# A change to a kernel

A Trainium2 kernel in raw Bass. Each change is traced through the code before it is run; then its result is given, and at the end why.

## The inputs

From the reference program:

~~~python
D_MODEL = 2048
BATCH = 1
SEQ = 512
DEPTH = 1
HEAD_DIM = 64
N_Q_HEADS = 16
N_KV_HEADS = 2
GROUP = N_Q_HEADS // N_KV_HEADS
WINDOW = 128
BLOCK = 128
ROT_DIM = HEAD_DIM // 4
ROPE_THETA = 500000.0
Q_W = N_Q_HEADS * HEAD_DIM
KV_W = N_KV_HEADS * HEAD_DIM
SSM_W = D_MODEL // 2
SSM_GC = 16
SSM_G = SSM_W // SSM_GC
SSM_P = 64
D_FF = 4 * D_MODEL
MIX_W = Q_W + SSM_W
IN_W = Q_W + 2 * KV_W + SSM_W + 2 * D_MODEL
EPS = 1e-6
kernel_name = "hybrid_swa_sink_s5_gated_block"
_drawn_inputs = setup_inputs
def setup_inputs(seed: int = 0) -> dict:
    key = jax.random.key(seed)
    ks = jax.random.split(key, 24)
    f32 = jnp.float32
    nrm = lambda k, shp, s: jax.random.normal(k, shp, f32) * s
    x = jax.random.normal(ks[0], (BATCH, SEQ, D_MODEL), f32)
    gain = lambda k: 1.0 + nrm(k, (DEPTH, D_MODEL), 0.02)
    n_idx = jnp.arange(SSM_P, dtype=f32)
    lam_re = -0.5 + nrm(ks[9], (DEPTH, SSM_G, SSM_P), 0.01)
    lam_im = jnp.pi * n_idx[None, None, :] + nrm(ks[10], (DEPTH, SSM_G, SSM_P), 0.01)
    log_dt = jax.random.uniform(ks[11], (DEPTH, SSM_G), f32, math.log(1e-3), math.log(1e-1))
    return {
        "x": x,
        "norm_mix_pre": gain(ks[1]),
        "norm_mix_post": gain(ks[2]),
        "norm_mlp_pre": gain(ks[3]),
        "norm_mlp_post": gain(ks[4]),
        "w_in": nrm(ks[5], (DEPTH, D_MODEL, IN_W), D_MODEL ** -0.5),
        "sinks": nrm(ks[6], (DEPTH, N_Q_HEADS), 0.5),
        "lam_re": lam_re,
        "lam_im": lam_im,
        "log_dt": log_dt,
        "b_re": nrm(ks[12], (DEPTH, SSM_G, SSM_P, SSM_GC), (2 * SSM_GC) ** -0.5),
        "b_im": nrm(ks[13], (DEPTH, SSM_G, SSM_P, SSM_GC), (2 * SSM_GC) ** -0.5),
        "c_re": nrm(ks[14], (DEPTH, SSM_G, SSM_GC, SSM_P), (2 * SSM_P) ** -0.5),
        "c_im": nrm(ks[15], (DEPTH, SSM_G, SSM_GC, SSM_P), (2 * SSM_P) ** -0.5),
        "d_skip": nrm(ks[16], (DEPTH, SSM_G, SSM_GC), 1.0),
        "w_glu": nrm(ks[17], (DEPTH, SSM_W, 2 * SSM_W), SSM_W ** -0.5),
        "w_branch": nrm(ks[18], (DEPTH, MIX_W, D_MODEL), (MIX_W // 2) ** -0.5),
        "w_out": nrm(ks[19], (DEPTH, D_MODEL, D_MODEL), D_MODEL ** -0.5),
        "w_up": nrm(ks[20], (DEPTH, D_MODEL, D_FF), D_MODEL ** -0.5),
        "w_down": nrm(ks[21], (DEPTH, D_FF, D_MODEL), D_FF ** -0.5),
    }
def setup_inputs(seed=0):
    import zlib
    import numpy as np
    out = dict(_drawn_inputs(seed))
    spreads = {}
    factors = {'norm_mix_pre': 2.876,
     'norm_mix_post': 3.72,
     'norm_mlp_pre': 14.307,
     'norm_mlp_post': 52.522,
     'sinks': 6.081,
     'lam_re': 200.0,
     'lam_im': 38.0,
     'log_dt': 39.944,
     'b_re': 52.896,
     'b_im': 52.96,
     'c_re': 52.76,
     'c_im': 53.168}
    for name, (base, spread) in spreads.items():
        noise = np.random.default_rng([zlib.crc32(name.encode()), seed]).standard_normal(out[name].shape)
        drawn = base * np.exp(spread * noise) if base else spread * noise
        out[name] = __import__('jax').numpy.asarray(drawn.astype(out[name].dtype))
    for name, factor in factors.items():
        out[name] = (out[name] * factor).astype(out[name].dtype)
    return out
~~~

## The kernel

This version passes the check below. Parts that the changes do not touch are left out, as marked.

~~~python
from contextlib import ExitStack
import numpy as np
import concourse.bass as bass
from concourse import mybir
F32 = mybir.dt.float32
F32R = mybir.dt.float32r
I32 = mybir.dt.int32
ALU = mybir.AluOpType
ACT = mybir.ActivationFunctionType
AX = mybir.AxisListType.X
P = 128
T = 512
D = 2048
# ... lines 14 to 17 left out
ROT, THETA = 16, 500000.0
EPS = 1e-6
KT = D // P
# ... lines 21 to 29 left out
TT_N = T // P
U_Q, U_U, U_GATE = 0, 20, 36
U_GLU, U_BR, U_OUT, U_UP = 100, 116, 148, 180
# ... lines 33 to 39 stand in the diff
WIN = 192
LOG2E = 1.4426950408889634
# ... lines 42 to 46 left out
class Count:
    def __init__(self, sem):
        self.sem, self.n, self.turn, self.per = sem, 0, None, 0
# ... lines 50 to 52 left out
        self.turn, self.per, self.at = turn, per, self.n
# ... lines 54 to 59 left out
def build(nc, wstream, wdown, xT, x_rows, gains, gain_rows, params, b_rows, b_state, c_pad, consts, cols, out):
    gate_dram = nc.dram_tensor("gate_scratch", [16, P, 2 * T], F32, kind="Internal").ap()
    a_dram = nc.dram_tensor("a_scratch", [N_PAIR, P, 7, 2, 256], F32, kind="Internal").ap()
    x1_dram = nc.dram_tensor("x1_scratch", [TT_N, P, D], F32, kind="Internal").ap()
# ... lines 64 to 66 left out
    def at(name, shape, kib, dt=F32):
        return nc.alloc_sbuf_tensor_at(name, [P] + shape, dt, offset=base + int(kib * 1024))
    RAW = at("w_raw", [RING, 4, 256], 0)
    WH = at("w_hi", [RING, 4, 256], 16, F32R)
    WL = at("w_lo", [RING, 4, 256], 32, F32R)
# ... lines 72 to 106 left out
    CST = [at(f"c_stage{k}", [2, 4, 2, 32], kib) for k, kib in enumerate((188.75, 202.5))]
# ... lines 108 to 126 left out
    HH2F = at("x1_squares_unused", [D], 152)
    JUNK = at("squares_unused", [TT_N, T], 72)
# ... lines 129 to 145 stand in the diff
    RSTD2 = at("rstd_mlp", [T], 202.5)
    G1C = at("gain_row", [T], 204.5)
    SSQ = at("row_square_sums", [TT_N, 4], 206.5)
    ROW = at("row_scalars", [8, TT_N], 206.5625)
    PW = at("powers", [NPOW, 2, ST], 204.5)
    MAG = at("decay_squared", [ST], 206.75)
    GAIN = at("gain", [4, KT], 206.875)
    COLS = at("cols", [32], 207.125)
# ... lines 154 to 158 left out
    RS = at("softmax_sum", [2, 8], 207.5)
    assert 207.5625 * 1024 + base <= nc.sbuf_usable_end
    D_SKIP, SINK, EPS_C = 0, 8, 24
    with ExitStack() as ctx:
        main = ctx.enter_context(nc.psum_tensor("main", [P, 4, T], F32))
        side = ctx.enter_context(nc.psum_tensor("side", [P, 4, T], F32))
        def sem(name):
            return ctx.enter_context(nc.semaphore(name))
        raw_landed = [sem(f"raw_landed{s}") for s in range(RING)]
        hi_ready, lo_ready, unit_done = sem("hi_ready"), sem("lo_ready"), sem("unit_done")
# ... lines 169 to 199 left out
        yh_ready, yl_ready, oah_ready, oal_ready = (
            sem("yh_ready"), sem("yl_ready"), sem("oah_ready"), sem("oal_ready"))
        sig_ready, osh_ready, osl_ready = sem("sig_ready"), sem("osh_ready"), sem("osl_ready")
        ga_landed, gb_landed, br_ready, mh_ready, ml_ready = (
            sem("ga_landed"), sem("gb_landed"), sem("br_ready"), sem("mh_ready"), sem("ml_ready"))
        sq_ready, row_done, row_std, x1_ready, x1_stored = (
            sem("sq_ready"), sem("row_done"), sem("row_std"), sem("x1_ready"), [sem(f"x1_stored{t}") for t in range(TT_N)])
        xr_landed, g1_landed, g3_landed = (
            [sem(f"xr_landed{t}") for t in range(TT_N)], sem("g1_landed"), sem("g3_landed"))
        turned, h2h_ready, h2l_ready, row_mixed = (
            sem("turned"), sem("h2h_ready"), sem("h2l_ready"), sem("row_mixed"))
        x1sq_ready, diag_ready, spread_done, rstd2_ready = (
# ... lines 212 to 223 stand in the diff
            whole = t + 1 if t % 2 == 0 else t + k // 4 + 1
            return whole + 3 * (t // 2)
# ... lines 226 to 249 stand in the diff
        def group_of(slot, first):
            return [slot - first] if 0 <= slot - first < 8 else []
        def window(g):
            return slice(P, 2 * P) if g < 2 else slice(0, WIN)
# ... lines 254 to 263 left out
        def _(sp):
# ... lines 265 to 267 left out
            for k in (2, 3):
                sp.dma_start(XT[:, k], xT[k]).then_inc(x_first[k], 16)
            for n in range(1, RING):
                if n >= 2:
                    sp.wait_ge(*x_pair(n))
                sp.dma_start(RAW[:, n], wstream[n].rearrange("p (k m) -> p k m", k=4)).then_inc(raw_landed[n], 16)
            with sp.Fori(1, N_UNIT // RING) as i:
                for s in range(RING):
                    sp.wait_ge(lo_ready, (i - 1) * RING + s + 1)
# ... lines 277 to 297 stand in the diff
            nc.gpsimd.memset(ONES[:], 1.0).then_inc(ones_set, 1)
# ... lines 299 to 329 left out
            ptt = nc.gpsimd.tensor_tensor
# ... lines 331 to 409 left out
            def load_gain(b):
                pool.dma_start(G1C[:], gain_rows[0:1, b * T:b * T + T].to_broadcast([P, T])).then_inc(g1_landed, 16)
# ... lines 412 to 419 left out
            pool.wait_ge(unit_done, U_OUT + 28)
# ... lines 421 to 471 stand in the diff
                act.wait_ge(raw_landed[s], turns * 16 + 16)
                if not isinstance(n, int) or n >= RING:
                    act.wait_ge(unit_done, n - (RING - 1))
                nc.scalar.activation(WH[:, s], RAW[:, s], ACT.Copy).then_inc(hi_ready, 1)
# ... lines 476 to 739 left out
            act.wait_ge(x1sq_ready, TT_N)
            nc.scalar.activation(ROW[:, 3], ROW[:, 2], ACT.Sqrt, bias=COLS[:, EPS_C:EPS_C + 1],
                                 scale=1.0 / D).then_inc(std_ready, 1)
# ... lines 743 to 745 left out
            nc.scalar.activation(RSTD2[:], side[:, 3], ACT.Copy).then_inc(rstd2_ready, 1)
            for t in range(TT_N):
                act.wait_ge(x1_stored[t], 16)
            def plain_hi(k):
# ... lines 750 to 765 stand in the diff
                    unit(U_UP + 8 * h, j)
                    if h == 1 and j == 0:
                        sums_hi(0)
                    if j in (1, 5):
                        plain_hi(2 * h - 1 + j // 4)
# ... lines 771 to 840 stand in the diff
            def link(ins):
                ins.then_inc(dve_step, 1)
                step.n += 1
                v.wait_ge(dve_step, step.value())
            def link_to(ins, sem_, value):
                ins.then_inc(sem_, 1)
                v.wait_ge(sem_, value)
            tt, stt, ts = nc.vector.tensor_tensor, nc.vector.scalar_tensor_tensor, nc.vector.tensor_scalar
# ... lines 849 to 1344 left out
            def up(k):
                v.wait_ge(unit_done, U_UP + 4 * k + 4)
                x = OPS[:, 0:4].rearrange("p (m h) c -> p m (h c)", m=2)
# ... lines 1348 to 1358 stand in the diff
                    v.wait_ge(std_ready, 2)
                    link(nc.vector.reciprocal(ROW[:, 3], ROW[:, 3]))
                    for t in range(TT_N):
# ... lines 1362 to 1367 left out
            for h in range(1, N_GROUP):
                for j in range(8):
                    unit(U_UP + 8 * h, j)
                    if h == 1 and j == 0:
                        plain_lo(0)
                        sums_lo(0)
                    if j in (1, 5):
                        up(2 * h - 1 + j // 4)
                    if j in (2, 6):
# ... lines 1377 to 1475 stand in the diff
            def product(n, s, banks, m0, xh, xl, k0, first, last, between=None, ready=None, halves=False):
                if halves:
                    pe.wait_ge(first_lo, 1)
                else:
                    pe.wait_ge(lo_ready, n + 1)
                for k in range(4):
                    if halves and k == 2:
                        pe.wait_ge(lo_ready, n + 1)
                    if ready is not None:
                        ready(k)
                    for m in range(2):
                        wh, wl = WH[:, s, k, m * P:m * P + P], WL[:, s, k, m * P:m * P + P]
# ... lines 1488 to 1725 left out
            def half_product(p, j):
                pe.wait_ge(lo_ready, U_UP + j + 1)
                for k in range(4):
                    if k % 2 == 0:
                        pe.wait_ge(h2l_ready, 8 * p + 2 * j + k // 2 + 1)
                    for m in range(2):
                        wh, wl = (w[:, j % 4, k, m * P:m * P + P] for w in (WH, WL))
# ... lines 1733 to 1748 left out
            for h in range(N_GROUP):
                for j in range(4 if h == 0 else 0, 8):
# ... lines 1751 to 1754 left out
                    product(U_UP + 8 * h + j, j % 4, main, 2 * (j // 4), H2H, H2L, 4 * (j % 4), j % 4 == 0, j % 4 == 3)
                    if h == 0 and j == 5:
                        pe.wait_ge(diag_ready, 1)
# ... lines 1758 to 1773 stand in the diff
                for j in range(n):
# ... lines 1775 to 1791 stand in the diff
           for b in blocks for k in range(kts[0], kts[1], 4)]
    return got
def wide_units(w):
    return [w[2 * P * k:2 * P * (k + 1), T * b:T * (b + 1)].reshape(2, P, T).transpose(1, 0, 2).reshape(P, 2 * T)
# ... lines 1796 to 1800 left out
def stream(w_in, w_glu, w_branch, w_out, w_up):
# ... lines 1802 to 1805 left out
    first = units(w_in[:, :q][:, order], in_pairs(4), (0, KT))
# ... lines 1807 to 1816 left out
        g += units(w_up, [(4 * h, 4 * h + 1), (4 * h + 2, 4 * h + 3)], (0, KT))
# ... lines 1818 to 1826 stand in the diff
    half = ROT // 2
    inv = np.float32(THETA) ** (-np.arange(half, dtype=np.float32) * np.float32(2.0) / np.float32(ROT))
    ang = np.arange(T, dtype=np.float32)[None, :] * inv[:, None].astype(np.float32)
# ... lines 1830 to 1840 left out
    return np.concatenate([cos, sin, np.eye(P, dtype=np.float32), rest], axis=1)
# ... lines 1842 to 1863 left out
    one = {k: v[0] for k, v in a.items() if k != "x"}
# ... lines 1865 to 1893 left out
~~~

## The check

Each version is built for the chip and then run in the instruction-level simulator with its race detector on. The run must end, and the outputs must be finite and agree with the reference within bounds. A version can fail by a data race, a semaphore race, a deadlock, NaN or inf, wrong values, a read of memory that it has not written, or a refusal by the build. The simulator fills memory that was never written with NaN and refuses most reads of bytes that still belong to an earlier tile.

## Change 1, to the kernel above

~~~diff
--- before.py
+++ after.py
@@ -33,7 +33,7 @@
 N_GROUP = FF // 512
 N_UNIT = U_UP + 8 * N_GROUP
 N_PAIR = FF // 256
-N_ROUND, N_SET = 8, 128
+N_ROUND, PER, N_SET = 5, 6, 120
 B_GATE, B_GLU, B_BR, B_OUT, B_UP = 9, 25, 33, 49, 53
 B_END = B_UP + N_PAIR
 N_SLOT0 = 24
@@ -129,17 +129,19 @@
     XR = [at(f"x_rows{t}", [D], kib) for t, kib in enumerate((176, 184, 192, 112))]
     OPS = at("a_blocks", [9, 256], 168)
     STG = at("a_blocks_hi_lo", [7, 2, 256], 177, F32R)
-    RAWD = at("wd_raw", [2, 4, T], 0)
-    WHD = at("wd_hi", [2, 4, T], 16, F32R)
-    WLD = at("wd_lo", [2, 4, T], 32, F32R)
+    RAWD = [at(f"wd_raw{k}", [3, T], kib) for k, kib in enumerate((191, 0, 6))]
+    TS = [at(f"wd_sums{k}", [2, T], kib) for k, kib in enumerate((197, 12))]
+    T3 = [at(f"wd_third{k}", [T], kib) for k, kib in enumerate((204.5, 188))]
+    WHD = [at(f"wd_hi{k}", [4, T], kib, F32R) for k, kib in enumerate((16, 24, 64))]
+    WLD = [at(f"wd_lo{k}", [4, T], kib, F32R) for k, kib in enumerate((32, 40, 191))]
     ACC = at("mlp_acc", [2, 7, 2, T], 48)
-    G3 = at("gain_row_last", [D], 104)
-    AF = at("a_first_group", [4, 4, 2, 256], 112)
-    AS = at("a_second_group", [4, 3, 2, 256], 144)
-    TS = at("wd_sums", [5, T], 191)
-    JUNK2 = at("final_squares_unused", [T], 177)
+    AF = [at(f"a_first_group{k}", [4, 2, 256], kib) for k, kib in enumerate((112, 120, 128, 136, 168, 104))]
+    AS = [at(f"a_second_group{k}", [3, 2, 256], kib) for k, kib in enumerate((144, 150, 156, 162, 176, 182))]
+    PLAIN = [at(f"wd_plain{k}", [4, T], kib) for k, kib in enumerate((128, 136, 168, 104))]
+    X1F = [at(f"x1_back{t}", [D], kib) for t, kib in enumerate((144, 152, 160, 176))]
+    G3 = at("gain_row_last", [D], 0)
+    JUNK2 = at("final_squares_unused", [2, T], 8)
     DG = at("rstd_diagonal", [TT_N, P], 192)
-    X1F = at("x1_all", [TT_N, D], 112)
     RSTD = at("rstd", [T], 199)
     IDENT = at("ident", [P], 201)
     ONES = at("ones", [P], 202)
@@ -212,12 +214,13 @@
             sem("x1sq_ready"), sem("diag_ready"), sem("spread_done"), sem("rstd2_ready"))
         a_ready, sums_ready, ops_hi, ops_lo, a_stored = (
             sem("a_ready"), sem("sums_ready"), sem("ops_hi"), sem("ops_lo"), sem("a_stored"))
-        ax_landed, ay_landed = [sem(f"ax_landed{k}") for k in range(4)], [sem(f"ay_landed{k}") for k in range(4)]
-        wd_landed, wd_sum, wd_hi, wd_lo, wd_done = (
-            [sem("wd_landed0"), sem("wd_landed1")], sem("wd_sum"), sem("wd_hi"), sem("wd_lo"), sem("wd_done"))
-        prod_done, prod_read, early_ready = sem("prod_done"), sem("prod_read"), sem("early_ready")
-        block_ready, fsq_ready, scaled, fb_ready, fstd_ready = (
-            sem("block_ready"), sem("fsq_ready"), sem("scaled"), sem("fb_ready"), sem("fstd_ready"))
+        ax_landed, ay_landed = [sem(f"ax_landed{k}") for k in range(PER)], [sem(f"ay_landed{k}") for k in range(PER)]
+        wd_landed, plain_landed = [sem(f"wd_landed{k}") for k in range(3)], [sem(f"plain_landed{k}") for k in range(4)]
+        wd_sum, wd_third, wd_hi, wd_lo, wd_done = (
+            sem("wd_sum"), sem("wd_third"), sem("wd_hi"), sem("wd_lo"), sem("wd_done"))
+        prod_done, prod_read, block_ready = sem("prod_done"), sem("prod_read"), sem("block_ready")
+        tail_done, row_sum, fsq_ready, scaled, fb_ready, fstd_ready = (
+            sem("tail_done"), sem("row_sum"), sem("fsq_ready"), sem("scaled"), sem("fb_ready"), sem("fstd_ready"))
         x1_back, out_ready, out_stored = sem("x1_back"), sem("out_ready"), sem("out_stored")
         dve_step = sem("dve_step")
         def x1_count(t, k):
@@ -226,24 +229,47 @@
         def out_banks(i):
             return main if i % 2 else side
         S11, S12, S21, S22, S4, S5, S7 = range(7)
-        FIRST = ((0, 2, S21), (1, 1, S5), (2, 0, S12), (3, 3, S22))
-        SECOND = ((0, 0, S11), (1, 2, S4), (2, 1, S7))
+        FIRST = ((0, 3, S21), (1, 2, S5), (2, 1, S22), (3, 0, S12))
+        SECOND = ((0, 2, S4), (1, 1, S7), (2, 0, S11))
         def is_first(s):
-            return s // 4 % 2 == 0
+            return s // PER % 2 == 0
         def products_of(s):
             return FIRST if is_first(s) else SECOND
         def first_product(s):
-            return 7 * (s // 8) + (0 if is_first(s) else 4)
+            return 7 * (s // (2 * PER)) + (0 if is_first(s) else 4)
         def prod_banks(k):
             return (side if k % 4 < 2 else main)[:, 2 * (k % 2):2 * (k % 2) + 2]
-        def sums_until(s):
-            return 12 * (s // 8) + (s % 8 + 1 if is_first(s) else 4 + 2 * (s % 4 + 1))
+        def third_of(s):
+            return s // (2 * PER) * PER + s % PER
         def used(s, half):
-            if s % 4 == 3:
+            if s >= N_SET:
+                return wd_done, 4 * N_ROUND * (PER - 1) + 2 * (s - N_SET) + half + 1
+            if s % PER == PER - 1:
                 return prod_done, first_product(s) + (2 if half == 0 else len(products_of(s)))
-            return wd_done, 6 * (s // 4) + 2 * (s % 4) + half + 1
+            return wd_done, 2 * (PER - 1) * (s // PER) + 2 * (s % PER) + half + 1
         def weights_of(s):
             return slice(0, 3) if is_first(s) else slice(1, 4)
+        def set_buffer(s):
+            return (s % 2, s % 2, s % 2, s % 2, 2, 0)[max(0, s - N_SET + 2)] if s >= N_SET else s % 2
+        def pair_sums(s):
+            return TS[s % 2], RAWD[s % 3], RAWD[s % 3][:, slice(1, 3) if is_first(s) else slice(0, 2)]
+        def set_part(s, half):
+            if s >= N_SET:
+                return PLAIN[s - N_SET][:, 2 * half:2 * half + 2]
+            if half == (1 if is_first(s) else 0):
+                return TS[s % 2][:]
+            return RAWD[s % 3][:, 1:3] if is_first(s) else T3[third_of(s) % 2][:].unsqueeze(1)
+        def part_ops(s, half):
+            return slice(2 * half, 2 * half + (1 if half and s < N_SET and not is_first(s) else 2))
+        N_PROD = 14 * N_ROUND
+        def plain_banks(t):
+            return (main if t < 2 else side)[:, t % 2:t % 2 + 3:2]
+        def last_rows(t):
+            return ACC[:, 1, 2 * (t // 2):2 * (t // 2) + 2, t % 2]
+        def first_rows(t):
+            return ACC[:, 0, 2 * (t // 2):2 * (t // 2) + 2, t % 2]
+        def scaled_rows(t):
+            return ACC[:, 1, 4 + t] if t < TT_N - 1 else ACC[:, 0, 6]
         block = ctx.enter_context(nc.Block())
         def x_pair(r):
             return x_landed[r % 4], 16 if r <= 5 else 32
@@ -277,21 +303,41 @@
                     sp.dma_start(RAW[:, s], wstream[i * RING + s].rearrange("p (k m) -> p k m", k=4)
                                  ).then_inc(raw_landed[s], 16)
             for s in range(N_SET):
-                if s < 2:
-                    sp.wait_ge(lo_ready, N_UNIT - 2 + 2 * s)
+                if s == 0:
+                    sp.wait_ge(lo_ready, N_UNIT - 4)
+                elif s < 3:
+                    sp.wait_ge(lo_ready, N_UNIT - 3 + s)
                 else:
-                    sp.wait_ge(wd_sum, sums_until(s - 2))
-                    if is_first(s - 2):
-                        sp.wait_ge(wd_lo, 2 * s - 3)
-                sp.dma_start(RAWD[:, s % 2, weights_of(s)], wdown[s // 8, s % 4][:, weights_of(s)]
-                             ).then_inc(wd_landed[s % 2], 16)
+                    sp.wait_ge(wd_sum, s - 2)
+                    if is_first(s - 3):
+                        sp.wait_ge(wd_lo, 2 * s - 5)
+                    else:
+                        sp.wait_ge(wd_third, third_of(s - 3) + 1)
+                if s == PER:
+                    sp.wait_ge(a_stored, 16 * N_PAIR)
+                    sp.wait_ge(unit_done, N_UNIT)
+                    for kk in (4, 5):
+                        sp.dma_start(AF[kk][:], a_dram[kk][:, 0:4]).then_inc(ax_landed[kk], 16)
+                        sp.dma_start(AS[kk][:], a_dram[kk][:, 4:7]).then_inc(ay_landed[kk], 16)
+                sp.dma_start(RAWD[s % 3][:], wdown[s // (2 * PER) % 2, s // (4 * PER) * PER + s % PER][:, weights_of(s)]
+                             ).then_inc(wd_landed[s % 3], 16)
+            sp.wait_ge(prod_done, N_PROD - 3)
+            for s in range(4):
+                sp.dma_start(PLAIN[s][:], wdown[s // 2, N_PAIR - 2 + s % 2]).then_inc(plain_landed[s], 16)
+            sp.wait_ge(prod_done, N_PROD)
+            sp.dma_start(G3[:], gain_rows[1:2].to_broadcast([P, D])).then_inc(g3_landed, 16)
+            for t in range(TT_N):
+                sp.dma_start(X1F[t][:], x1_dram[t]).then_inc(x1_back, 16)
             n = 0
-            for t in (2, 3, 0, 1):
+            for t, parts in enumerate((1, 1, 1, 2)):
                 for cb in range(2):
-                    n += 1
-                    sp.wait_ge(out_ready, n)
-                    sp.dma_start(out[t][:, cb * 1024:cb * 1024 + 1024].rearrange("p (n c) -> p n c", n=2),
-                                 ACC[:, cb, 2 * (t // 2):2 * (t // 2) + 2, t % 2]).then_inc(out_stored, 16)
+                    x = (first_rows, scaled_rows)[cb](t)
+                    for c in range(parts):
+                        n += 1
+                        sp.wait_ge(out_ready, n)
+                        r = slice(c * (2 // parts), (c + 1) * (2 // parts))
+                        sp.dma_start(out[t][:, cb * 1024 + r.start * T:cb * 1024 + r.stop * T].rearrange("p (n c) -> p n c", c=T),
+                                     x[:, r]).then_inc(out_stored, 16)
             sp.wait_ge(out_stored, 16 * n)
         @block.gpsimd
         def _(pool):
@@ -421,51 +467,50 @@
             load_x(3)
             def block_sums(k):
                 pool.wait_ge(a_ready, k + 1)
-                ptt(OPS[:, 4:6], OPS[:, 0:2], OPS[:, 2:4], ALU.add)
-                ptt(OPS[:, 6], OPS[:, 1], OPS[:, 0], ALU.subtract)
-                ptt(OPS[:, 7], OPS[:, 0], OPS[:, 3], ALU.add)
-                ptt(OPS[:, 8], OPS[:, 2], OPS[:, 3], ALU.subtract).then_inc(sums_ready, 1)
+                ptt(OPS[:, 4:6], OPS[:, 1:3], OPS[:, 0:1].to_broadcast([P, 2, 256]), ALU.subtract)
+                ptt(OPS[:, 6], OPS[:, 1], OPS[:, 3], ALU.subtract)
+                ptt(OPS[:, 7:9], OPS[:, 0:3:2], OPS[:, 3:4].to_broadcast([P, 2, 256]), ALU.subtract).then_inc(sums_ready, 1)
+            def store_blocks(k, n):
                 pool.wait_ge(ops_lo, k + 1)
-                pool.dma_start(a_dram[k], STG[:].bitcast(F32)).then_inc(a_stored, 16)
-            def weight_sums(s):
-                b12, b11, b22, b21 = (RAWD[:, s % 2, k] for k in range(4))
-                t0 = 3 * (s % 2)
-                pool.wait_ge(wd_landed[s % 2], 16 * (s // 2 + 1))
-                if s >= 2:
-                    pool.wait_ge(wd_lo, 2 * s - 2)
-                if is_first(s):
-                    ptt(TS[:, t0], b12, b22, ALU.subtract)
-                    ptt(TS[:, t0 + 1], b11, b12, ALU.add).then_inc(wd_sum, 1)
-                else:
-                    ptt(TS[:, t0], b11, b22, ALU.add)
-                    ptt(TS[:, t0 + 1], b21, b11, ALU.subtract).then_inc(wd_sum, 1)
-                    pool.wait_ge(wd_lo, 2 * s)
-                    ptt(TS[:, 2], b21, b22, ALU.add).then_inc(wd_sum, 1)
-            def early(cb, i):
-                pool.wait_ge(prod_read, 7 * (12 + cb) + 7)
+                pool.dma_start(a_dram[k][:, 0:n], STG[:, 0:n].bitcast(F32)).then_inc(a_stored, 16)
+            def third_sum(s):
+                n = third_of(s)
+                pool.wait_ge(wd_landed[s % 3], 16 * (s // 3 + 1))
+                if n >= 2:
+                    last = (n - 2) // PER * 2 * PER + PER + (n - 2) % PER
+                    pool.wait_ge(wd_lo, 2 * last + 2)
+                ptt(T3[n % 2][:], RAWD[s % 3][:, 0], RAWD[s % 3][:, 1], ALU.subtract).then_inc(wd_third, 1)
+            COMBINE = ((S22, S12, ALU.add), (S22, S21, ALU.subtract), (S12, S5, ALU.add), (S22, S11, ALU.add),
+                       (S21, S4, ALU.add), (S11, S4, ALU.add), (S11, S7, ALU.add), (S11, S5, ALU.subtract))
+            def combine(cb, i):
+                o, y, op = COMBINE[i]
                 x = ACC[:, cb]
-                o, y = ((S22, S11), (S11, S4), (S11, S7))[i]
+                pool.wait_ge(prod_read, 7 * (2 * N_ROUND - 2 + cb) + (4 if i < 3 else 7))
                 if i:
-                    pool.wait_ge(early_ready, 3 * cb + i)
-                ptt(x[:, o], x[:, o], x[:, y], ALU.add).then_inc(early_ready, 1)
-            def by_gain(cb, i, slot):
-                pool.wait_ge(fsq_ready, 8 * cb + 2 * i + 2)
+                    pool.wait_ge(block_ready, 8 * cb + i)
+                ptt(x[:, o], x[:, o], x[:, y], op).then_inc(block_ready, 1)
+            def by_gain(i):
+                pool.wait_ge(fsq_ready, 2 * i + 2)
                 pool.wait_ge(g3_landed, 16)
-                r = slice(cb * 1024 + (slot % 2) * T, cb * 1024 + (slot % 2) * T + T)
-                x = ACC[:, cb, slot]
-                ptt(x, x, G3[:, r].unsqueeze(1).to_broadcast([P, 2, T]), ALU.mult).then_inc(scaled, 1)
-            for k in range(N_PAIR - 1):
+                x = ACC[:, 0, i]
+                ptt(x, x, G3[:, i % 2 * T:i % 2 * T + T].unsqueeze(1).to_broadcast([P, 2, T]), ALU.mult).then_inc(scaled, 1)
+            for k in range(N_PAIR - 2):
                 block_sums(k)
-            weight_sums(0)
-            weight_sums(1)
-            block_sums(N_PAIR - 1)
-            for s in range(2, N_SET):
-                weight_sums(s)
-                if s in (113, 114, 115, 121, 122, 123):
-                    early((s - 113) // 8, (s - 113) % 8)
-                if s >= 124:
-                    by_gain(0, s - 124, (S12, S22, S21, S11)[s - 124])
-            by_gain(1, 0, S12)
+                store_blocks(k, 7)
+            for k in range(N_PAIR - 2, N_PAIR):
+                store_blocks(k, 4)
+            for s in range(N_SET):
+                if not is_first(s):
+                    third_sum(s)
+                for cb in range(2):
+                    first = N_SET - 3 * PER + 2 * PER * cb
+                    if first + 2 <= s < first + 5:
+                        combine(cb, s - first - 2)
+                    if s == first + 5:
+                        for i in range(3, 8):
+                            combine(cb, i)
+            for i in range(4):
+                by_gain(i)
         @block.scalar
         def _(act):
             def hi(n, s, turns):
@@ -750,16 +795,20 @@
                 act.wait_ge(a_ready, k + 1)
                 if k >= 1:
                     act.wait_ge(a_stored, 16 * k)
-                nc.scalar.activation(STG[:, 0:7:6, 0], OPS[:, 0:4:3], ACT.Copy).then_inc(ops_hi, 1)
+                if k < N_PAIR - 2:
+                    nc.scalar.activation(STG[:, 0:7:6, 0], OPS[:, 0:4:3], ACT.Copy).then_inc(ops_hi, 1)
+                else:
+                    nc.scalar.activation(STG[:, 0:4, 0], OPS[:, 0:4], ACT.Copy).then_inc(ops_hi, 1)
             def sums_hi(k):
-                act.wait_ge(sums_ready, k + 1)
-                nc.scalar.activation(STG[:, 1:6, 0], OPS[:, 4:9], ACT.Copy).then_inc(ops_hi, 1)
-            def load_first(r, kk):
-                act.wait_ge(a_stored, 16 * (4 * r + kk + 1))
-                act.dma_start(AF[:, kk], a_dram[4 * r + kk][:, 0:4]).then_inc(ax_landed[kk], 16)
-            def load_second(r, kk):
-                act.wait_ge(a_stored, 16 * (4 * r + kk + 1))
-                act.dma_start(AS[:, kk], a_dram[4 * r + kk][:, 4:7]).then_inc(ay_landed[kk], 16)
+                if k < N_PAIR - 2:
+                    act.wait_ge(sums_ready, k + 1)
+                    nc.scalar.activation(STG[:, 1:6, 0], OPS[:, 4:9], ACT.Copy).then_inc(ops_hi, 1)
+            def load_first(k):
+                act.wait_ge(a_stored, 16 * (k + 1))
+                act.dma_start(AF[k % PER][:], a_dram[k][:, 0:4]).then_inc(ax_landed[k % PER], 16)
+            def load_second(k):
+                act.wait_ge(a_stored, 16 * (k + 1))
+                act.dma_start(AS[k % PER][:], a_dram[k][:, 4:7]).then_inc(ay_landed[k % PER], 16)
             plain_hi(0)
             for h in range(1, N_GROUP):
                 for j in range(8):
@@ -771,70 +820,66 @@
                     if j in (2, 6):
                         sums_hi(2 * h - 1 + j // 4)
                     if h == 4 and j >= 4:
-                        load_first(0, j - 4)
-                        load_second(0, j - 4)
+                        load_first(j - 4)
+                        load_second(j - 4)
             def down_hi(s, half):
                 if s < 2:
                     act.wait_ge(unit_done, N_UNIT - 3 + 2 * s + half)
+                elif s == N_SET + 2:
+                    act.wait_ge(block_ready, 8)
+                elif s == N_SET + 3:
+                    act.wait_ge(*used(N_SET, half))
                 else:
                     act.wait_ge(*used(s - 2, half))
-                t0 = 3 * (s % 2)
-                if is_first(s):
-                    if half == 0:
-                        act.wait_ge(wd_landed[s % 2], 16 * (s // 2 + 1))
-                    else:
-                        act.wait_ge(wd_sum, sums_until(s))
-                    x = RAWD[:, s % 2, 1:3] if half == 0 else TS[:, t0:t0 + 2]
-                    nc.scalar.activation(WHD[:, s % 2, 2 * half:2 * half + 2], x, ACT.Copy).then_inc(wd_hi, 1)
+                if s >= N_SET:
+                    act.wait_ge(plain_landed[s - N_SET], 16)
+                elif half == (1 if is_first(s) else 0):
+                    act.wait_ge(wd_sum, s + 1)
+                elif half == 0:
+                    act.wait_ge(wd_landed[s % 3], 16 * (s // 3 + 1))
                 else:
-                    act.wait_ge(wd_sum, sums_until(s) - 1 + half)
-                    if half == 0:
-                        nc.scalar.activation(WHD[:, s % 2, 0:2], TS[:, t0:t0 + 2], ACT.Copy).then_inc(wd_hi, 1)
-                    else:
-                        nc.scalar.activation(WHD[:, s % 2, 2], TS[:, 2], ACT.Copy).then_inc(wd_hi, 1)
-            def block_squares(cb, i, slot):
-                act.wait_ge(block_ready, 4 * cb + i + 1)
-                for q in range(2):
-                    n = 8 * cb + 2 * i + q
-                    if n:
-                        act.wait_ge(fsq_ready, n)
-                    if slot == S11 and q == 1:
-                        act.wait_ge(prod_read, 7 * (14 + cb) + 7)
-                    t, c = 2 * (slot // 2) + q, 2 * cb + slot % 2
-                    nc.scalar.activation(JUNK2[:], ACC[:, cb, slot, q], ACT.Square,
-                                         accum_out=SSQ[:, t, c:c + 1]).then_inc(fsq_ready, 1)
+                    act.wait_ge(wd_third, third_of(s) + 1)
+                nc.scalar.activation(WHD[set_buffer(s)][:, part_ops(s, half)], set_part(s, half), ACT.Copy).then_inc(wd_hi, 1)
             down_hi(0, 0)
             down_hi(0, 1)
             down_hi(1, 0)
             down_hi(1, 1)
             plain_hi(N_PAIR - 1)
-            sums_hi(N_PAIR - 1)
-            for s in range(N_SET):
-                if s + 2 < N_SET:
-                    down_hi(s + 2, 0)
-                    down_hi(s + 2, 1)
-                if s == 0:
-                    act.dma_start(G3[:], gain_rows[1:2].to_broadcast([P, D])).then_inc(g3_landed, 16)
-                if s // 8 % 2 == 1 and s // 16 < N_ROUND - 1:
-                    if is_first(s):
-                        load_first(s // 16 + 1, s % 4)
-                    else:
-                        load_second(s // 16 + 1, s % 4)
-                if 120 <= s < 124:
-                    block_squares(0, s - 120, (S12, S22, S21, S11)[s - 120])
-                if s == 123:
-                    for t in range(TT_N):
-                        act.dma_start(X1F[:, t], x1_dram[t]).then_inc(x1_back, 16)
-            def row_root(g):
-                act.wait_ge(fb_ready, g + 2)
-                r = slice(2 - 2 * g, 4 - 2 * g)
-                nc.scalar.activation(ROW[:, 5, r], ROW[:, 4, r], ACT.Sqrt, bias=COLS[:, EPS_C:EPS_C + 1],
+            for s in range(N_SET + 2):
+                down_hi(s + 2, 0)
+                down_hi(s + 2, 1)
+                if s < N_SET and s // (2 * PER) % 2 == 1:
+                    k = (s // (4 * PER) + 1) * PER + s % PER
+                    if is_first(s) and k < N_PAIR:
+                        load_first(k)
+                    elif not is_first(s) and k < N_PAIR - 2:
+                        load_second(k)
+            for i in range(4):
+                act.wait_ge(prod_read, N_PROD + i + 1)
+                for q in range(2):
+                    if 2 * i + q:
+                        act.wait_ge(fsq_ready, 2 * i + q)
+                    nc.scalar.activation(JUNK2[:, 0], ACC[:, 0, i, q], ACT.Square,
+                                         accum_out=SSQ[:, 2 * (i // 2) + q, i % 2:i % 2 + 1]).then_inc(fsq_ready, 1)
+            for t in range(TT_N - 1):
+                act.wait_ge(row_sum, t + 1)
+                act.wait_ge(fsq_ready, 2 * TT_N + t)
+                nc.scalar.activation(JUNK2[:], last_rows(t), ACT.Square,
+                                     accum_out=ROW[:, 6, t:t + 1]).then_inc(fsq_ready, 1)
+                act.wait_ge(fsq_ready, 2 * TT_N + t + 1)
+                act.wait_ge(fb_ready, 2)
+                nc.scalar.activation(ROW[:, 7, t:t + 1], ROW[:, 6, t:t + 1], ACT.Sqrt, bias=ROW[:, 4, t:t + 1],
                                      scale=1.0 / D).then_inc(fstd_ready, 1)
-            for i, slot in enumerate((S12, S22, S21)):
-                block_squares(1, i, slot)
-            row_root(0)
-            block_squares(1, 3, S11)
-            row_root(1)
+            t = TT_N - 1
+            for m in range(2):
+                act.wait_ge(row_sum, t + m + 1)
+                act.wait_ge(fsq_ready, 2 * TT_N + t + m)
+                nc.scalar.activation(JUNK2[:, 0], last_rows(t)[:, m], ACT.Square,
+                                     accum_out=ROW[:, 5 + m, t:t + 1]).then_inc(fsq_ready, 1)
+            act.wait_ge(fsq_ready, 2 * TT_N + t + 2)
+            act.wait_ge(fb_ready, 3)
+            nc.scalar.activation(ROW[:, 7, t:t + 1], ROW[:, 6, t:t + 1], ACT.Sqrt, bias=ROW[:, 4, t:t + 1],
+                                 scale=1.0 / D).then_inc(fstd_ready, 1)
         @block.vector
         def _(v):
             step = Count(dve_step)
@@ -1348,11 +1393,16 @@
                 link_to(tt(x, main[:, 2 * (k % 2):2 * (k % 2) + 2], both(RSTD2[:]), ALU.mult), bank_read, B_UP + k + 1)
                 link_to(stt(out=x, in0=x, scalar=0.0, in1=x, op0=ALU.max, op1=ALU.mult), a_ready, k + 1)
             def plain_lo(k):
-                v.wait_ge(ops_hi, 2 * k + 1)
-                tt(STG[:, 0:7:6, 1], OPS[:, 0:4:3], STG[:, 0:7:6, 0].bitcast(F32), ALU.subtract)
+                if k < N_PAIR - 2:
+                    v.wait_ge(ops_hi, 2 * k + 1)
+                    tt(STG[:, 0:7:6, 1], OPS[:, 0:4:3], STG[:, 0:7:6, 0].bitcast(F32), ALU.subtract)
+                else:
+                    v.wait_ge(ops_hi, N_PAIR - 1 + k)
+                    link_to(tt(STG[:, 0:4, 1], OPS[:, 0:4], STG[:, 0:4, 0].bitcast(F32), ALU.subtract), ops_lo, k + 1)
             def sums_lo(k):
-                v.wait_ge(ops_hi, 2 * k + 2)
-                link_to(tt(STG[:, 1:6, 1], OPS[:, 4:9], STG[:, 1:6, 0].bitcast(F32), ALU.subtract), ops_lo, k + 1)
+                if k < N_PAIR - 2:
+                    v.wait_ge(ops_hi, 2 * k + 2)
+                    link_to(tt(STG[:, 1:6, 1], OPS[:, 4:9], STG[:, 1:6, 0].bitcast(F32), ALU.subtract), ops_lo, k + 1)
             for j in range(4, 8):
                 unit(U_UP, j)
                 if j == 6:
@@ -1377,99 +1427,96 @@
                         plain_lo(2 * h - 1 + j // 4)
                     if j in (3, 7):
                         sums_lo(2 * h - 1 + j // 4)
+            def two_sums(s):
+                o, raw, pair_ = pair_sums(s)
+                one = raw[:, 0:1] if is_first(s) else raw[:, 2:3]
+                v.wait_ge(wd_landed[s % 3], 16 * (s // 3 + 1))
+                if s >= 2:
+                    v.wait_ge(wd_lo, 2 * s - 2)
+                elif s == 1:
+                    v.wait_ge(lo_ready, N_UNIT)
+                tt(o[:], one.to_broadcast([P, 2, T]), pair_, ALU.add).then_inc(wd_sum, 1)
             def down_lo(s, half):
                 v.wait_ge(wd_hi, 2 * s + half + 1)
-                t0 = 3 * (s % 2)
-                r = slice(2 * half, 2 * half + 2)
-                if is_first(s):
-                    x = RAWD[:, s % 2, 1:3] if half == 0 else TS[:, t0:t0 + 2]
-                elif half == 0:
-                    x = TS[:, t0:t0 + 2]
-                else:
-                    x, r = TS[:, 2:3], slice(2, 3)
-                tt(WLD[:, s % 2, r], x, WHD[:, s % 2, r].bitcast(F32), ALU.subtract).then_inc(wd_lo, 1)
+                r, b = part_ops(s, half), set_buffer(s)
+                tt(WLD[b][:, r], set_part(s, half), WHD[b][:, r].bitcast(F32), ALU.subtract).then_inc(wd_lo, 1)
             def gather(s, j):
                 k, slot = first_product(s) + j, products_of(s)[j][2]
-                o = ACC[:, s // 8 % 2, slot]
+                o = ACC[:, s // (2 * PER) % 2, slot]
                 v.wait_ge(prod_done, k + 1)
-                if s < 16:
+                if s < 4 * PER:
                     ins = nc.vector.tensor_copy(o, prod_banks(k))
                 else:
                     ins = tt(o, prod_banks(k), o, ALU.add)
                 ins.then_inc(prod_read, 1)
-            def add(cb, o, y, op=ALU.add):
-                link(tt(ACC[:, cb, o], ACC[:, cb, o], ACC[:, cb, y], op))
-            def last_first(cb):
-                v.wait_ge(prod_read, 7 * (14 + cb) + 4)
-                v.wait_ge(early_ready, 3 * cb + 3)
-                add(cb, S22, S12)
-                add(cb, S22, S21, ALU.subtract)
-                link_to(tt(ACC[:, cb, S12], ACC[:, cb, S12], ACC[:, cb, S5], ALU.add), block_ready, 4 * cb + 1)
-                tt(ACC[:, cb, S11], ACC[:, cb, S11], ACC[:, cb, S5], ALU.subtract)
-                add(cb, S21, S4)
-            def last_second(cb, j):
-                k = 7 * (14 + cb) + 4 + j
-                v.wait_ge(prod_done, k + 1)
-                ps = prod_banks(k)
-                x = ACC[:, cb, S11]
-                if j < 2:
-                    o = (S22, S21)[j]
-                    tt(ACC[:, cb, o], ps, ACC[:, cb, o], ALU.add).then_inc(block_ready, 1)
-                    link_to(tt(x, ps, x, ALU.add), prod_read, k + 1)
-                else:
-                    tt(x[:, 0], ps[:, 0], x[:, 0], ALU.add).then_inc(block_ready, 1)
-                    link_to(tt(x[:, 1], ps[:, 1], x[:, 1], ALU.add), prod_read, k + 1)
+            two_sums(0)
             down_lo(0, 0)
+            two_sums(1)
             down_lo(0, 1)
             down_lo(1, 0)
+            two_sums(2)
             up(N_PAIR - 1)
             down_lo(1, 1)
             plain_lo(N_PAIR - 1)
-            sums_lo(N_PAIR - 1)
             for s in range(N_SET):
-                last = s >= N_SET - 16
+                if s + 3 < N_SET:
+                    two_sums(s + 3)
                 n = len(products_of(s))
                 for half, js in enumerate((range(0, 2), range(2, n))):
-                    for j in js if s % 4 == 3 else ():
-                        if last and not is_first(s):
-                            last_second(s // 8 % 2, j)
-                        else:
-                            if last and j == 3:
-                                v.wait_ge(early_ready, 3 * (s // 8 % 2) + 1)
-                            gather(s, j)
-                    if s + 2 < N_SET:
-                        down_lo(s + 2, half)
-                if last and s % 8 == 3:
-                    last_first(s // 8 % 2)
-            def gained(slot):
-                x = ACC[:, 1, slot]
-                g = G3[:, 1024 + (slot % 2) * T:1024 + (slot % 2) * T + T]
-                return tt(x, x, g.unsqueeze(1).to_broadcast([P, 2, T]), ALU.mult)
-            def rows_mean(g):
-                r = slice(2 - 2 * g, 4 - 2 * g)
-                v.wait_ge(fsq_ready, 14 + 2 * g)
-                link_to(nc.vector.reduce_sum(ROW[:, 4, r], SSQ[:, r], AX), fb_ready, g + 2)
-            def rows_out(g):
-                r = slice(2 - 2 * g, 4 - 2 * g)
-                v.wait_ge(fstd_ready, g + 1)
-                link(nc.vector.reciprocal(ROW[:, 6, r], ROW[:, 5, r]))
-                for t in range(2 - 2 * g, 4 - 2 * g):
-                    for cb in range(2):
-                        x = ACC[:, cb, 2 - 2 * g:4 - 2 * g, t % 2]
-                        y = X1F[:, t, cb * 1024:cb * 1024 + 1024].rearrange("p (n c) -> p n c", n=2)
-                        stt(out=x, in0=x, scalar=ROW[:, 6, t:t + 1], in1=y,
-                            op0=ALU.mult, op1=ALU.add).then_inc(out_ready, 1)
-            v.wait_ge(g3_landed, 16)
-            v.wait_ge(fsq_ready, 12)
-            gained(S22)
-            rows_mean(0)
-            link(gained(S21))
-            v.wait_ge(x1_back, 16 * TT_N)
-            v.wait_ge(scaled, 5)
-            rows_out(0)
-            rows_mean(1)
-            link(gained(S11))
-            rows_out(1)
+                    for j in js if s % PER == PER - 1 else ():
+                        gather(s, j)
+                    down_lo(s + 2, half)
+            down_lo(N_SET + 2, 0)
+            down_lo(N_SET + 2, 1)
+            down_lo(N_SET + 3, 0)
+            down_lo(N_SET + 3, 1)
+            for i in range(4):
+                k = N_PROD + i
+                v.wait_ge(prod_done, k + 1)
+                v.wait_ge(block_ready, 8)
+                tt(ACC[:, 0, i], prod_banks(k), ACC[:, 0, i], ALU.add).then_inc(prod_read, 1)
+            G3L = G3[:, 1024:2048].rearrange("p (n c) -> p n c", n=2)
+            v.wait_ge(fsq_ready, 8)
+            link(tt(ROW[:, 4], SSQ[:, :, 0], SSQ[:, :, 1], ALU.add))
+            link_to(ts(ROW[:, 4], ROW[:, 4], 1.0 / D, EPS, ALU.mult, ALU.add), fb_ready, 2)
+            def row_inverse(t):
+                v.wait_ge(fstd_ready, t + 1)
+                link(nc.vector.reciprocal(ROW[:, 7, t:t + 1], ROW[:, 7, t:t + 1]))
+            def rows_out(t, cb, r=slice(0, 2)):
+                x = (first_rows, scaled_rows)[cb](t)[:, r]
+                y = X1F[t][:, cb * 1024 + r.start * T:cb * 1024 + r.stop * T].rearrange("p (n c) -> p n c", c=T)
+                stt(out=x, in0=x, scalar=ROW[:, 7, t:t + 1], in1=y, op0=ALU.mult, op1=ALU.add).then_inc(out_ready, 1)
+            def half_sum(m):
+                t = TT_N - 1
+                v.wait_ge(tail_done, t + m + 1)
+                link_to(tt(last_rows(t)[:, m], plain_banks(t)[:, m], last_rows(t)[:, m], ALU.add), row_sum, t + m + 1)
+                tt(scaled_rows(t)[:, m], last_rows(t)[:, m], G3L[:, m], ALU.mult)
+            v.wait_ge(block_ready, 16)
+            for t in range(TT_N - 1):
+                v.wait_ge(tail_done, t + 1)
+                link_to(tt(last_rows(t), plain_banks(t), last_rows(t), ALU.add), row_sum, t + 1)
+                if t == 0:
+                    v.wait_ge(g3_landed, 16)
+                tt(scaled_rows(t), last_rows(t), G3L, ALU.mult)
+                if t < TT_N - 2:
+                    v.wait_ge(x1_back, 16 * TT_N)
+                    row_inverse(t)
+                    v.wait_ge(scaled, 4)
+                    rows_out(t, 0)
+                    rows_out(t, 1)
+            half_sum(0)
+            row_inverse(TT_N - 2)
+            rows_out(TT_N - 2, 0)
+            t = TT_N - 1
+            v.wait_ge(fsq_ready, 2 * TT_N + t + 1)
+            stt(out=ROW[:, 4, t:t + 1], in0=ROW[:, 5, t:t + 1], scalar=1.0 / D, in1=ROW[:, 4, t:t + 1],
+                op0=ALU.mult, op1=ALU.add).then_inc(fb_ready, 1)
+            half_sum(1)
+            rows_out(TT_N - 2, 1)
+            row_inverse(t)
+            for cb in range(2):
+                for c in range(2):
+                    rows_out(t, cb, slice(c, c + 1))
         @block.tensor
         def _(pe):
             mm = nc.tensor.matmul
@@ -1758,16 +1805,17 @@
                         for t in range(TT_N):
                             ins = mm(side[:, 3, t * P:t * P + P], ONES[:], DG[:, t], start=True, stop=True)
                         ins.then_inc(spread_done, 1)
+            def down_mm(o, x, a, r, wh, wl, first, last):
+                mm(o, x[:, a, 0, r], wh, start=first, stop=False)
+                mm(o, x[:, a, 1, r], wh, start=False, stop=False)
+                return mm(o, x[:, a, 0, r], wl, start=False, stop=last)
             def down_product(s, j, o):
-                kk, k = s % 4, first_product(s) + j
+                kk = s % PER
                 op, a, _ = products_of(s)[j]
-                x = (AF if is_first(s) else AS).bitcast(F32R)
-                wh, wl = WHD[:, s % 2, op], WLD[:, s % 2, op]
-                for t in range(2):
-                    r = slice(t * P, t * P + P)
-                    mm(o[:, t], x[:, kk, a, 0, r], wh, start=kk == 0, stop=False)
-                    mm(o[:, t], x[:, kk, a, 1, r], wh, start=False, stop=False)
-                    ins = mm(o[:, t], x[:, kk, a, 0, r], wl, start=False, stop=kk == 3)
+                x = (AF if is_first(s) else AS)[kk].bitcast(F32R)
+                for q in range(2):
+                    ins = down_mm(o[:, q], x, a, slice(q * P, q * P + P), WHD[s % 2][:, op], WLD[s % 2][:, op],
+                                  kk == 0, kk == PER - 1)
                 return ins
             for s in range(N_SET):
                 n = len(products_of(s))
@@ -1775,17 +1823,50 @@
                     k = first_product(s) + j
                     if j in (0, 2):
                         pe.wait_ge(wd_lo, 2 * s + j // 2 + 1)
-                    if j == 0 and s // 8 % 2 == 0:
-                        pe.wait_ge((ax_landed if is_first(s) else ay_landed)[s % 4], 16 * (s // 16 + 1))
-                    if s % 4 == 0 and k >= 4:
+                    if j == 0 and s // (2 * PER) % 2 == 0:
+                        pe.wait_ge((ax_landed if is_first(s) else ay_landed)[s % PER], 16 * (s // (4 * PER) + 1))
+                    if s % PER == 0 and k >= 4:
                         pe.wait_ge(prod_read, k - 3)
-                    elif s % 4 == 0 and k >= 2:
+                    elif s % PER == 0 and k >= 2:
                         pe.wait_ge(bank_read, B_END + k - 3)
                     ins = down_product(s, j, prod_banks(k))
-                    if s % 4 == 3:
+                    if s % PER == PER - 1:
                         ins.then_inc(prod_done, 1)
                     elif j in (1, n - 1):
                         ins.then_inc(wd_done, 1)
+            WHOLE = ((1, 0), (3, 2))
+            def plain(s, kh, i, q, o, first, last):
+                w, b = WHOLE[kh][i % 2], set_buffer(s)
+                return down_mm(o, AF[s % 2].bitcast(F32R), 2 * kh + i // 2, slice(q * P, q * P + P),
+                               WHD[b][:, w], WLD[b][:, w], first, last)
+            s = N_SET
+            pe.wait_ge(ax_landed[0], 16 * (N_ROUND + 1))
+            for kh in range(2):
+                pe.wait_ge(wd_lo, 2 * s + kh + 1)
+                for i in range(4):
+                    if kh == 0:
+                        pe.wait_ge(prod_read, N_PROD + i - 3)
+                    for q in range(2):
+                        ins = plain(s, kh, i, q, prod_banks(N_PROD + i)[:, q], kh == 0, False)
+                ins.then_inc(wd_done, 1)
+            pe.wait_ge(ax_landed[1], 16 * (N_ROUND + 1))
+            pe.wait_ge(wd_lo, 2 * s + 4)
+            for i in range(4):
+                for q in range(2):
+                    for kh in range(2):
+                        ins = plain(s + 1, kh, i, q, prod_banks(N_PROD + i)[:, q], False, kh == 1)
+                ins.then_inc(prod_done, 1)
+            pe.wait_ge(wd_lo, 2 * s + 8)
+            for t in range(TT_N):
+                for n in range(2):
+                    if t % 2 == 0:
+                        pe.wait_ge(prod_read, N_PROD + t + n + 1)
+                    for kk in range(2):
+                        for kh in range(2):
+                            ins = plain(s + 2 + kk, kh, 2 * (t // 2) + n, t % 2, plain_banks(t)[:, n],
+                                        kk + kh == 0, kk + kh == 2)
+                    if t == TT_N - 1 or n == 1:
+                        ins.then_inc(tail_done, 1)
 def units(w, blocks, kts):
     t = w.reshape(w.shape[0] // P, P, w.shape[1] // P, P)
     got = [t[k:k + 4][:, :, list(b)].transpose(1, 0, 2, 3).reshape(P, 1024)
@@ -1818,9 +1899,9 @@
     assert len(g) == N_UNIT
     return np.stack(g)
 def down_sets(w):
-    t = w.reshape(N_ROUND, 4, 2, P, 2, 2, T)
-    b = np.stack([t[:, :, 0, :, :, 1], t[:, :, 0, :, :, 0], t[:, :, 1, :, :, 1], t[:, :, 1, :, :, 0]], axis=4)
-    return b.transpose(0, 3, 1, 2, 4, 5).reshape(2 * N_ROUND, 4, P, 4, T)
+    t = w.reshape(N_PAIR, 2, P, 2, 2, T)
+    b = np.stack([t[:, 0, :, :, 1], t[:, 0, :, :, 0], t[:, 1, :, :, 1], t[:, 1, :, :, 0]], axis=3)
+    return b.transpose(2, 0, 1, 3, 4)
 def by_partition(v):
     return v.reshape(-1, P).T
 def shape_constants():
~~~

### Trace

1. Diff, hunk by hunk.
   - Constants: N_ROUND=5, PER=6, N_SET=120.
   - SBUF map: RAWD becomes three buffers; TS, T3, WHD, WLD, AF, AS, PLAIN, X1F, G3 and JUNK2 are placed anew.
   - Semaphores: wd_landed ×3, plain_landed ×4, wd_third, tail_done, row_sum.
   - Helpers: FIRST/SECOND, used, set_buffer, set_part, plain_banks.
   - SP: weight, PLAIN, G3 and X1F loads, then output stores.
   - Pool: block_sums, third_sum, combine, by_gain.
   - ACT: loads and down_hi for sets 0..123, squares and roots.
   - DVE: two_sums, down_lo, gathers, tail.
   - PE: down_product, then plain products for sets 120..123.
   - Host: down_sets reshaped to [cb, pair, P, 4, T].

2. Is the new algebra still a 2×2 product? OPS 0..3 are A11, A21, A12, A22. STG order is A11, A21−A11, A12−A11, A21−A22, A11−A22, A12−A22, A22. FIRST weights are b11, b22, b12+b11, b12+b22; SECOND weights are b21+b11, b21+b22, b11−b22. S12+S5 = A11(b12+b22)+(A12−A11)b22 = A11b12+A12b22. S21+S4 = (A21−A22)b11+A22(b21+b11) = A21b11+A22b21. S22+S12−S21+S11 reduces to A21b12+A22b22, and S11+S4+S7−S5 to A11b11+A12b21. COMBINE reads S12 and S21 before altering them. The arithmetic is right.

3. Set indexing. Pair = s//24·6+s%6: s=0 gives 0, s=60 gives 12, s=119 gives 29. Pairs 30 and 31 are left for plain products: load_first at s=108, 109 gives k=30, 31 into AF[0], AF[1]. WHOLE ((1,0),(3,2)) picks b11, b12, then b21, b22, matching down_sets order b12, b11, b22, b21. This is consistent.

4. Can RAWD be overwritten early? For s, SP waits `wd_sum, s - 2`, so two_sums(s-3) is done. If s−3 is first it also waits wd_lo 2s−5, which is half 0 of s−3; otherwise it waits third_of(s-3)+1. At s=3 these are wd_sum 1 and wd_lo 1. Every reader of the old buffer is covered, and each wd_landed semaphore has one load in flight. TS reuse waits `wd_lo, 2 * s - 2`, both halves of s−2. Closed.

5. Do PLAIN loads hit live operands? They go to 128, 136, 168, 104 KiB, which are AF[2..5]. Their last use is sets 110..113, whose final products bring prod_done to 63+4=67. SP waits `prod_done, N_PROD - 3` = 67. Closed by that wait.

6. WHD[2] occupies 64–72 KiB. ACC is 48–104 KiB at 4 KiB per slot, so this is ACC[0] slots 4 and 5, S4 and S5. down_hi(122) waits `block_ready, 8`, the whole cb 0 combine, which has finished reading both. WLD[2] at 191–199 covers RAWD[0] and part of TS[0], last used by sets 117 and 118; DVE reaches down_lo(122) after its gather waits on prod_done for set 119, which PE signals only after waiting for the wd_lo of sets 117 and 118, and Pool's third_sum(117) precedes wd_hi of 117. Closed.

7. Do the plain PSUM banks close? N_PROD=70. Products 70..73 take main 0:2, main 2:4, side 0:2, side 2:4. PE waits prod_read 67+i before each, which covers product 66+i on that pair. The tail t=0 uses main banks 0 and 2, waiting 71 and 72; t=2 uses side 0 and 2, waiting 73 and 74. All four reads are covered.

8. Combine order on Pool: for cb 0, first=102, so combines 0..2 run at s=104..106 with prod_read 60, and 3..7 at s=107 with prod_read 63. The gathers at s=101 and s=107 supply those counts without needing later Pool work. No cycle shows there.

9. Weight buffers. set_buffer gives 120→0, 121→1, 122→2, 123→0. So set 123 rewrites WHD[0] and WLD[0], which PE reads in plain(120): `WHD[b][:, w], WLD[b][:, w]` with b=0. Which wait orders this? down_hi(123) runs `act.wait_ge(*used(N_SET, half))`, with used returning `wd_done, 4 * N_ROUND * (PER - 1) + 2 * (s - N_SET) + half + 1` = 100+half+1, i.e. 101 and 102.

10. What is wd_done by then? PE increments it by `elif j in (1, n - 1)`, twice per set, for sets with s%6 below 5. One group of six gives 5·2=10; 120/6=20 groups give 200. The general branch agrees: used(118,1)=10·19+8+2=200. The plain(120) increments therefore carry the counter from 200 to 201 and 202. The waits for 101 and 102 were met around sets 60 and 61. They order nothing against plain(120).

11. Could another wait order it? ACT before down_hi(123): down_hi(121,1) waits used(119,1), prod_done 63+4+3=70, which is the end of set 119 and precedes plain(120). down_hi(122) waits block_ready 8, met after prod_read 63. plain_landed[2] and [3] hang on prod_done 67. wd_hi is produced by ACT itself. None requires a plain(120) matmul to have finished.
   DVE: down_lo(123) waits wd_hi 247 and 248, from the same ACT instructions; its last PE wait is the gather of set 119 at prod_done 70. The waits on prod_done 71 and above stand after down_lo(123). So WLD[0] is equally unprotected.

12. The overlap in time: after prod_done 70, PE runs 24 matmuls of 512 columns for kh=0 and 24 for kh=1 out of WHD[0]/WLD[0]. ACT meanwhile has one half of 121, two of 122, then writes WHD[0][0:2] and [2:4]. The Trainium skill's big-picture page says engines run in parallel and synchronise only through semaphores, and that unsynchronised access to the same memory is a real hazard. No printed semaphore orders these accesses, in SBUF, whatever the timing.

13. Remaining places. PE waits `wd_lo, 2 * s + 8` = 248 before the tail, reachable. G3 at 0–8 KiB loads after prod_done 70, past RAWD[1] and RAWD[2] use by sets 118 and 119. SSQ columns 0 and 1 are written by block squares before ROW[:, 4] is formed after fsq_ready 8. No earlier hang is visible.

14. Forecast: the sum over sets 0..119 and the algebra hold, and the run should reach the plain products. There the write of set 123 into WHD[0] by ACT, and into WLD[0] by DVE, is unordered with PE's reads for set 120, since 101 stands where the counter is already 200. The race detector should report this on any schedule; wrong values would be a secondary consequence.

Verdict before the run: it fails with a data race (chance of passing: 4 in 100).

### Result

The version failed with a data race.

~~~text
RaceCondition: Single-core race (core 0)
WRITE(wd_hi0_136) without proper synchronization with prior op READ(wd_hi0_136) which is PE instruction #10945, but this WRITE is only synchronized with PE instructions through #10934.
Prior Instruction I-19072 :  PE Matmult out=[dt.float32@main_set+1536:[[2048, 128], [1, 512]]] in=[dt.float32r@wd_hi0_136_set:[[2048, 128], [1, 512]], dt.float32r@a_first_group0_143_set+384:[[2048, 128], [1, 128]]] start_tensor_calc=False stop_tensor_calc=False tile_size=(128, 128) tile_position=(0, 0) 
Current Instruction I-4073 : ACT Activation wait:S[plain_landed3]>=16 out=[dt.float32r@wd_hi0_136_set:[[2048, 128], [1, 1024]]] in=[dt.float32@wd_plain3_158_set:[[2048, 128], [1, 1024]], 0, 1, 0] func=ActivationFunctionType.Copy  update:S[wd_hi]++1
~~~

## Trying a fix

Steps 9 to 11 found it: I-4073 is down_hi(123) writing wd_hi0, and PE #10945 is a plain(120) read. #10934, the last PE instruction covered, fits prod_done 70. The repair must count twenty groups of ten in `used`, giving 201 and 202.

~~~diff
--- before.py
+++ after.py
@@ -244,5 +244,5 @@
         def used(s, half):
             if s >= N_SET:
-                return wd_done, 4 * N_ROUND * (PER - 1) + 2 * (s - N_SET) + half + 1
+                return wd_done, 8 * N_ROUND * (PER - 1) + 2 * (s - N_SET) + half + 1
             if s % PER == PER - 1:
                 return prod_done, first_product(s) + (2 if half == 0 else len(products_of(s)))
~~~

Counts 201 and 202 follow the last plain(120) reads of each weight half, so ACT is held, and DVE follows through wd_hi. The new waits could deadlock if plain(120) needed set 123 or anything behind it on ACT or DVE; it needs `ax_landed[0]` at 96, wd_lo 241 and 242 and prod_read up to 70, all supplied earlier. The tail reaches wd_lo 248 afterwards. The remaining risk is a fault in the final rows or stores that the race hid. Chance of passing: 86 in 100.

The patched version passed the check.

The run confirms that no race or deadlock remains under the check; the patched version was not run on a chip. The patch cures the fault: the waits now follow the reads for set 120. It gives up only the unsafe overlap of `down_hi(123)` with those reads, and keeps the rest of the change. The printed lines show no other place to mend.

## Why change 1 failed

Engines are ordered only by semaphores, as the Trainium skill's big-picture page states, so the result on a chip could be wrong too: set 123's weights could replace set 120's in the middle of a product. Before the change no weight set followed the numbered ones, and `used` counted every reuse with `6 * (s // 4) + 2 * (s % 4) + half + 1` or with `prod_done`, which kept pace with the sets. After the change a round has four groups of `PER` sets, and each group adds `2 * (PER - 1)` to `wd_done`, so the numbered sets leave it at `8 * N_ROUND * (PER - 1)`. The new branch had half of that.

The trace in hindsight. The forecast was right. Steps 9 to 11 decided it: the wait of 101 against a counter at 200, and the search for any other ordering.

Step 10 is loose in one detail: "met around sets 60 and 61". Sets 0 to 59 give 100, and set 60 gives both 101 and 102.

The failing run settles the `WHD[0]` write. The `WLD[0]` race of step 11 is not in the message; by the code it was open too, and the patched version closes it through wd_hi. Wrong values as a consequence (step 14) were not seen in a run.

To carry over. When a new closed-form semaphore target is added for an extra tail of work, count the increments made by all earlier work and compare with it. A target that the counter has passed before the new work starts does not order that work, and the reused buffer is unprotected unless something else, such as another wait or an explicit drain, orders its last readers.
